# A change to a kernel

A Trainium2 kernel in raw Bass. Each change is traced through the code before it is run; then its result is given, and at the end why.

## The inputs

From the reference program:

~~~python
D_MODEL = 1024
BATCH = 1
SEQ = 512
DEPTH = 2
GRID_W = 64
CTX_LEN = 256
CHUNK = 128
A_HEADS = 4
A_HEAD_DIM = 128
A_W = A_HEADS * A_HEAD_DIM
B_GROUPS = 4
B_GROUP_DIM = 128
B_W = B_GROUPS * B_GROUP_DIM
AB_IN = 3 * A_W + 2 * B_W
AB_OUT = A_W + B_W
C_HEADS = 16
C_KV_HEADS = 4
C_GROUP = C_HEADS // C_KV_HEADS
C_HEAD_DIM = 64
C_Q_W = C_HEADS * C_HEAD_DIM
C_KV_W = C_KV_HEADS * C_HEAD_DIM
C_IN = 2 * C_Q_W + 2 * C_KV_W
WINDOW = 128
Q_BLOCK = 128
ROPE_BASE = 10000.0
NORM_EPS = 1e-6
NEG_INF = -1e30
N_EVEN = (DEPTH + 1) // 2
N_ODD = DEPTH // 2
DEPTH_2 = 1
N_META = 16
SSD_HEAD_DIM = 64
SSD_INNER = D_MODEL
SSD_HEADS = SSD_INNER // SSD_HEAD_DIM
SSD_GROUPS = 2
SSD_STATE = 128
SSD_CONV = 4
SB_HEAD_DIM = 64
SB_WIDTH = D_MODEL
SB_HEADS = SB_WIDTH // SB_HEAD_DIM
MIX_WIDTH = SSD_INNER + SB_WIDTH
D_FF = 256 * ((8 * D_MODEL // 3 + 255) // 256)
FFN_CONV = 3
EPS = 1e-6
XBC_WIDTH = SSD_INNER + 2 * SSD_GROUPS * SSD_STATE
OFF_Z = 0
OFF_XBC = OFF_Z + SSD_INNER
def setup_inputs(seed=0):
    out = dict(first_inputs(seed))
    for name, value in second_inputs(seed + 1).items():
        if name != "x":
            out[name + "_2"] = value
    return out
def setup_inputs(seed=0):
    import zlib
    import numpy as np
    out = dict(_drawn_inputs(seed))
    spreads = {}
    factors = {'ctx': 2.9,
     'norm_g': 5.743,
     'v_norm_g': 8.0,
     'spatial_b': 8.0,
     'sink_logit': 8.0,
     'ssd_conv_b_2': 6.845,
     'ffn_conv_b_2': 8.0}
    for name, (base, spread) in spreads.items():
        noise = np.random.default_rng([zlib.crc32(name.encode()), seed]).standard_normal(out[name].shape)
        drawn = base * np.exp(spread * noise) if base else spread * noise
        out[name] = __import__('jax').numpy.asarray(drawn.astype(out[name].dtype))
    for name, factor in factors.items():
        out[name] = (out[name] * factor).astype(out[name].dtype)
    return out
~~~

## The kernel

This version passes the check below. Parts that the changes do not touch are left out, as marked.

~~~python
from contextlib import ExitStack
import numpy as np
import concourse.bass as bass
from concourse import mybir
ALU = mybir.AluOpType
ACT = mybir.ActivationFunctionType
AX = mybir.AxisListType
F32 = mybir.dt.float32
F32R = mybir.dt.float32r
P = 128
D = 1024
KC = D // P
S = 512
# ... lines 14 to 33 left out
XBC = 1536
XC = XBC // P
# ... lines 36 to 47 left out
STREAM = [("uv", 8, 1), ("ga", 4, 1), ("xb", 4, 1), ("gb", 4, 1), ("wo_ab", 8, 1),
          ("q", 8, 1), ("kv", 4, 1), ("gc", 8, 1), ("wo_c", 8, 1),
          ("dt", 1, 1), ("xbc", 12, 1), ("z", 8, 1), ("sb", 24, 1),
# ... lines 51 to 80 left out
    def wait(self, but=0):
        n = self.n - but
        self.eng.wait_ge(self.sem, n if self.i is None else n + self.i * self.per)
# ... lines 84 to 89 left out
def shape_constants():
    r = np.arange(P)
    ident = np.eye(P)
    tri = (r[:, None] <= r[None, :]) * 1.0
    at_or_after = np.where(r[None, :] >= r[:, None], 0.0, NEG)
    at_or_before = np.where(r[None, :] <= r[:, None], 0.0, NEG)
    before = np.where(r[None, :] < r[:, None], 0.0, NEG)
# ... lines 97 to 108 left out
    odd_ctx = odd[:CTX // 2, 0::S // CTX].copy()
    odd[0], odd_ctx[0] = turns, turns[:CTX]
    seq = np.concatenate([even[:P], even[P:], odd[:P], odd[P:], odd_ctx], 1) / np.sqrt(S)
    parts = {"ident": ident, "tri": tri, "at_or_after": at_or_after, "at_or_before": at_or_before,
# ... lines 113 to 120 left out
def two_blocks(nc, x, c, ctx, c_ctx, norm_g, ada_w, ada_b, w_in_ab, v_norm_g, spatial_w, spatial_b,
# ... lines 122 to 126 left out
    with stack:
# ... lines 128 to 143 left out
        ident = sb("ident", [P, P])
        tri = sb("tri", [P, P])
        at_or_after = sb("at_or_after", [P, P])
        at_or_before = sb("at_or_before", [P, P])
        before = sb("before", [P, P])
        before_meta = sb("before_meta", [P, META])
        ones = sb("ones", [P, P])
# ... lines 151 to 159 left out
        neg_a = sb("neg_a", [P, 16])
# ... lines 161 to 225 left out
        xn_hi, xn_lo, zs, xbc = plan(("xn_hi", [P, KC, T2], F32R), ("xn_lo", [P, KC, T2], F32R),
                                     ("zs", [P, KC, TP]), ("xbc", [P, XC + 1, TP]))
# ... lines 228 to 234 left out
        assert size([P, XC + 1, TP]) <= 2 * size([P, KC, T2])
        ssd_plan = (
            ("xst", [P, XC, P]), ("b_tok", [P, 2, 2 * P]), ("xdt", [P, D]), ("xdd", [P, D]),
            ("seg", [P, 16, P]), ("cexp", [P, 16, P]), ("prev", [P, D]),
            ("dt_t", [P, P]), ("dt_k", [P, 16]), ("adt", [P, 16]), ("acs", [P, 2, 32]), ("dec", [P, 32]), ("cb", [P, 2, P]))
        xst, b_tok, xdt, xdd, seg, cexp, prev, dt_t, dt_k, adt, acs, dec, cb = plan(*ssd_plan, start=mixer)
        ssd_odd = mixer + sum(size(shape) for _, shape in ssd_plan)
        xst_odd, xdt_odd = plan(("xst_odd", [P, XC, P]), ("xdt_odd", [P, D]), start=ssd_odd)
# ... lines 243 to 245 left out
        assert size([P, XC, P]) + size([P, D]) <= size([P, 2, T2]) + size([P, 3, T2])
        xst, xdt = (xst, xst_odd), (xdt, xdt_odd)
# ... lines 248 to 264 left out
        ps = stack.enter_context(nc.psum_tensor("ps", [P, 8 * 512], F32))
        def bank(b, n=1):
            return ps[:, 512 * b:512 * (b + n)]
        gemm_ps = [bank(0, 2), bank(2, 2)]
        pair_ps = [bank(4, 2), bank(6, 2)]
        def sem(name):
            return stack.enter_context(nc.semaphore(name))
        names = """vec_in x_in ctx_in consts_in small_in dft_in vec_turned cols_ready cond_ready x_turned ctx_ready x_ready
# ... lines 273 to 277 left out
            conv_in conv_done dt_e dt_l dt_ready chunk_in chunk_turned chunk_sums chunk_scaled chunk_b chunk_acs acs_sums acs_in dec_in dec_ready
# ... lines 279 to 336 left out
        PRE_ROWS = pair_ps[0][:, PAD:TP]
        FINAL_ROWS = bank(7)
        def rstd_rows(name, c0, n):
            base = NORMS[name][2]
            return pair_ps[0][:, base + c0:base + c0 + n]
        def y0_chunk(k):
            return zT[:, k if k < 4 else 8 + k, :]
        def att_lat(n):
            lo, hi = max(n - 1, 0), min(n + 1, S // P - 1)
            return lo, hi - lo + 1
        STEPS = [(g, c2, n) for g in range(4) for c2 in range(2) for n in range(S // P)]
        NS = len(STEPS)
        PER_PAIR = S // P
        def att_scores(par, w):
            return pair_ps[par][:, CTX - 1:S + w]
        def att_out(st):
# ... lines 353 to 358 stand in the diff
        SBN = 2 * len(SBU)
        SB_PAIRS = 8
        SB_SKEW = 3
        def sb_unit(u):
            m, v = divmod(u, len(SBU))
            par, blk = SBU[v]
            if blk == 0:
                return m, par, blk, 2 * 32, 0, META, u % SB_BUFS
            return m, par, blk, P, META + (blk - 1) * P, META + blk * P, u % SB_BUFS
# ... lines 368 to 386 left out
        def mix_ps(k):
            return (gemm_ps + pair_ps[1:])[MIX_PS[k]]
# ... lines 389 to 420 left out
        FFN_SUMS = pair_ps[1][:, PAD + CUT:TP]
# ... lines 422 to 425 left out
        def _(sp):
            for tile, rows in ((0, [(norm_g, "norm_g"), (ada_b, "ada_b"), (c, "c"), (c_ctx, "c_ctx"),
# ... lines 428 to 432 left out
                if tile == 1:
                    sp.dma_start(ident[:, :], consts[:, 0:P]).then_inc(s["consts_in"], 16)
# ... lines 435 to 456 left out
            for name, dst in (("tri", tri), ("at_or_after", at_or_after),
# ... lines 458 to 529 left out
            stream("xbc", plain(w_in_2, OFF_XBC))
# ... lines 531 to 565 left out
        def _(pool):
            steps = Steps(pool, s["pool_steps"])
            nc.gpsimd.memset(ones[:, :], 1.0).then_inc(s["fill_ready"], 1)
            nc.gpsimd.memset(zeros[:, :], 0.0).then_inc(s["fill_ready"], 1)
            nc.gpsimd.memset(eps[:, :], EPS).then_inc(s["fill_ready"], 1)
            def split(j):
                pool.sem_inc(s["gate"], 1)
# ... lines 573 to 601 left out
            for r, copy in ((at_or_after, masks[:, 0, :]), (at_or_before, masks[:, 1, :]), (ident, ident_r[:, :])):
                staged(nc.gpsimd.tensor_scalar(copy, r[:, :], 1.0, 0.0, ALU.mult, ALU.add))
            for g in range(4):
# ... lines 605 to 610 left out
                for c2 in range(2):
# ... lines 612 to 615 left out
                    pool.sem_inc(s["att_in"], 1)
                    if c2 == 0:
                        pool.wait_ge(s["vtok_ready"], 1)
                        staged(nc.gpsimd.tensor_copy(v_st[:, j, :, :], v_tok[:, :, HEAD * g:HEAD * g + HEAD]))
                        pool.sem_inc(s["att_in"], 1)
# ... lines 621 to 627 left out
            def gate(k):
                staged(nc.gpsimd.tensor_tensor(gated_rows(k), gated_rows(k), xbc[:, k, PAD:TP], ALU.mult))
                pool.sem_inc(s["gated"], 1)
            def gather_square(k, src, total, done):
# ... lines 632 to 636 left out
                pool.sem_inc(done, 1)
# ... lines 638 to 664 left out
        def _(act):
            steps = Steps(act, s["act_steps"])
            def norm_std(name):
                k0, tiles, _, _, _ = NORMS[name]
                act.wait_ge(s["ssq"], k0 + 1)
                nc.scalar.activation(stat[:, 0:len(tiles)], pair_ps[1][:, 0:len(tiles)], ACT.Sqrt,
# ... lines 671 to 685 left out
            def block_squares(name, i, parts, gemm_name=None):
                k0, _, _, sq, _ = NORMS[name]
                for j in range(2):
# ... lines 689 to 692 left out
                    act.sem_inc(s["gate"], 1)
# ... lines 694 to 700 left out
            def norm_hi(name, beside=None):
                _, _, _, _, hp = NORMS[name]
                hi, _, c = OPERAND[name]
                for k in range(KC):
# ... lines 705 to 707 left out
                    for _, c0, n, _, shift in norm_sources(name, k):
                        if shift is None:
                            ins = nc.scalar.copy(hi[:, c + k, c0:c0 + n], hp[:, k % 3, c0:c0 + n])
# ... lines 711 to 733 left out
            act.sem_inc(s_evac[0], 1)
            act.sem_inc(s_evac[1], 1)
            act.sem_inc(s["ada_acc"], ADA_RING)
            act.sem_inc(s["conv_done"], 2)
            act.sem_inc(s["z_evac"], 1)
            act.sem_inc(s["sb_y"], 1)
# ... lines 740 to 743 left out
            nc.scalar.copy(cond_w[:, :, 0:2], cond[:, :, :]).then_inc(s["cond_ready"], 1)
            def take_rows(j):
                act.wait_ge(s["ada_rows"], j + 1)
                nc.scalar.copy(m_rows[:, j * 4 * P:(j + 1) * 4 * P], ada_rows_at(j)).then_inc(s["rows_taken"], 1)
            nc.scalar.preload_act_table_set("sqrt_and_others")
            for k in range(0, KC, 2):
                act.wait_ge(s["x_turned"], KC + k // 2 + 1)
                nc.scalar.copy(ctxT[:, k:k + 2, :].rearrange("p k n -> p (k n)"), bank(k // 2 % 4))\
# ... lines 752 to 765 left out
            def shift_hi(a):
                act.wait_ge(s["mod_ready"], 3 + a)
                nc.scalar.copy(xm_hi[:, 4 * a:4 * a + 4, SX:XM], mod[:, 4 * a:4 * a + 4, :]).then_inc(s["xg_hi"], 1)
# ... lines 769 to 787 left out
            def uv_raw(n):
# ... lines 789 to 791 left out
                nc.scalar.copy(bn[:, 2 * n:2 * n + 2], o[:, SX:XM])
                nc.scalar.copy(zT[:, n, :], o[:, 0:SX]).then_inc(s_evac[b % 2], 1)
# ... lines 794 to 801 left out
            for n in range(UV_EARLY, KC):
                b = BLOCK0["uv"] + n
                act.wait_ge(s["slab_done"], block_done("uv", n + 1))
                nc.scalar.copy(zT[:, n, :], gemm_ps[b % 2][:, 0:SX]).then_inc(s_evac[b % 2], 1)
# ... lines 806 to 811 left out
            def take_pq(g):
# ... lines 813 to 815 left out
                nc.scalar.copy(pq[g % 2][:, :, :], ps[:, 4 * 512:4 * 512 + SX].rearrange("p (t n) -> p t n", t=SX // P // 2))\
                  .then_inc(s["pq_ready"], 1)
            def y0_hi(k):
# ... lines 819 to 824 left out
                nc.scalar.copy(op_hi[:, k, :], y0_chunk(k)).then_inc(s["op_hi"], 1)
# ... lines 826 to 834 left out
            for k in range(KC):
                b = BLOCK0["wo_ab"] + k
                act.wait_ge(s_evac[b % 2], 2 + b // 2)
                if k == 0:
                    nc.scalar.copy(xg_hi[:, :, S:XG], mod[:, 24:24 + KC, :]).then_inc(s["xg_hi"], 1)
# ... lines 840 to 844 left out
            def q_raw(n):
# ... lines 846 to 848 left out
                nc.scalar.copy(bn[:, n:n + 1], o[:, 512 + S // 2:513 + S // 2])
                nc.scalar.copy(two(q_t[:, n, :]), two(o)[:, :, 0:S // 2]).then_inc(s_evac[b % 2], 1)
# ... lines 851 to 855 left out
            for n in range(Q_EARLY, KC):
                b = BLOCK0["q"] + n
                act.wait_ge(s["slab_done"], block_done("q", n + 1))
                nc.scalar.copy(q_t[:, n, :], gemm_ps[b % 2][:, 0:S]).then_inc(s_evac[b % 2], 1)
            evacuate("kv", lambda b: kv_t[:, bass.ds(b, 1), :], wide, ACT.Copy)
            evacuate("gc", lambda b: g_t[:, bass.ds(b, 1), :], narrow, ACT.Silu)
            def sink_column(par, head):
                nc.scalar.copy(att_scores(par, 0)[:, 0:1], sink_raw[:, head:head + 1]).then_inc(s["sink_col"], 1)
# ... lines 864 to 877 left out
            def copy_turned(u):
                act.wait_ge(s["att_out"], NS + u + 1 - PT_BUFS)
                act.wait_ge(s["p_turned"], u + 1)
                nc.scalar.copy(pT[:, u % PT_BUFS, 0:S], bank(0)).then_inc(s["p_copied"], 1)
            def gated_hi(k):
                act.wait_ge(s["att_gate"], PER_PAIR * (k + 1))
                nc.scalar.copy(op_hi[:, k, 0:S], g_t[:, k, :]).then_inc(s["op_hi"], 1)
# ... lines 885 to 901 left out
            for k in range(KC):
                b = BLOCK0["wo_c"] + k
                act.wait_ge(s_evac[b % 2], 2 + b // 2)
                if k == 0:
                    nc.scalar.copy(xp_hi[:, :, 0:META], meta_g[:, :, :]).then_inc(s["xg_hi"], 1)
# ... lines 907 to 915 left out
            evacuate("dt", lambda b: two(xbc[:, XC, PAD:TP]), halves, ACT.Copy)
            act.wait_ge(s["pre_scales"], 1)
            nc.scalar.activation(pre_in[:, 9:18], pre_in[:, 0:9], ACT.Sqrt, bias=eps[:, 0:1]).then_inc(s["pre_sqrt"], 1)
            def xbc_raw(n):
                b = BLOCK0["xbc"] + n
                act.wait_ge(s["slab_done"], block_done("xbc", n + 1))
                nc.scalar.copy(two(xbc[:, n, PAD:TP]), halves(gemm_ps[b % 2])).then_inc(s_evac[b % 2], 1)
            act.wait_ge(s["meta_hp"], 1)
            nc.scalar.copy(xn_hi[:, :, 0:META], meta_n[:, :, :]).then_inc(s["meta_hi"], 1)
            for k in range(KC):
                act.wait_ge(s["hp"], HP0["pre"] + k + 1)
                nc.scalar.copy(xn_hi[:, k, META:T2], hp2[:, k % 3, META:T2]).then_inc(s["op_hi"], 1)
# ... lines 928 to 930 left out
            def conv_silu(b, j):
                act.wait_ge(s["conv_in"], b + 1)
                nc.scalar.activation(xbc[:, bass.ds(b, 1), PAD:TP], conv[:, j:j + 1, :], ACT.Silu)\
                  .then_inc(s["conv_done"], 1)
            g0, b0 = SLAB0["xbc"], BLOCK0["xbc"]
            def xbc_pair(i):
                for j in range(2):
# ... lines 938 to 940 left out
                    nc.scalar.activation(two(conv[:, j, :]), halves(gemm_ps[(b0 + j) % 2]), ACT.Identity,
                                         scale=cols[:, 1, bass.ds(2 * i + (j + XC * 3), 1)],
                                         bias=cols[:, 1, bass.ds(2 * i + (j + VEC_B["conv_b"]), 1)])\
                      .then_inc(s["conv_done"], 1)
                    nc.scalar.copy(two(xbc[:, bass.ds(2 * i + j, 1), PAD:TP].rearrange("p a n -> p (a n)")),
# ... lines 946 to 948 left out
            steps(nc.scalar.activation(neg_a[:, :], a_log[:, :], ACT.Exp))
# ... lines 950 to 957 left out
            with act.Fori(2, XC // 2) as i:
                xbc_pair(i)
            conv_silu(XC - 2, 0)
            act.wait_ge(s["dt_ready"], 1)
            nc.scalar.copy(dt_t[0:16, :], xbc[0:16, XC, 0:P]).then_inc(s["chunk_in"], 1)
            act.wait_ge(s["conv_done"], 2 * XC - 4)
            steps(nc.scalar.copy(xst[0][:, 0:XC - 2, :], xbc[:, 0:XC - 2, 0:P]))
            conv_silu(XC - 1, 1)
            act.wait_ge(s["conv_done"], 2 * XC - 2)
            steps.wait()
            nc.scalar.copy(xst[0][:, XC - 2:XC, :], xbc[:, XC - 2:XC, 0:P]).then_inc(s["chunk_in"], 1)
            g0z = SLAB0["z"]
            def take_z(n):
                act.wait_ge(s["slab_done"], g0z + n + 1)
                nc.scalar.copy(two(zs[:, n, PAD:TP]), halves(gemm_ps[0])).then_inc(s["z_evac"], 1)
            g0 = SLAB0["sb"]
            def take(m, kind, done):
# ... lines 975 to 979 left out
                                                   scale=ATT_SCALE)
                else:
                    ins = nc.scalar.copy(two((ks, vs)[kind - 1][:, m, :]), seg2(gemm_ps[0]))
                ins.then_inc(s["sb_evac"], 1)
            def clear_other(m):
                for half in range(2):
                    h = slice(HEAD * (1 - half), HEAD * (2 - half))
                    nc.scalar.copy(qs[m][h, half, :], zeros[h, 0:1].to_broadcast([HEAD, T2]))
# ... lines 988 to 998 stand in the diff
                                         ACT.Exp).then_inc(s["chunk_e"], 1)
                    if g == 0 and more:
                        chunk_in(i, j + 1)
                    elif g == 0:
                        act.wait_ge(s["ssd_used"], NT)
                        clear_other(0)
                        take(0, 0, g0 + 1)
                if more:
                    take_z(2 * (2 * i + j) + 1)
                else:
                    take(0, 1, g0 + 2)
                act.wait_ge(s["dec_in"], j + 1 + 2 * i)
                nc.scalar.activation(dec[:, :], acs[:, j % 2, :], ACT.Exp).then_inc(s["dec_ready"], 1)
                for g in range(2):
                    act.wait_ge(s["seg_ready"], 2 * j + g + 1 + 4 * i)
                    nc.scalar.activation(seg[:, 8 * g:8 * g + 8, :], seg[:, 8 * g:8 * g + 8, :], ACT.Exp)\
# ... lines 1015 to 1022 stand in the diff
            nc.scalar.activation(zs[:, :, PAD:TP], zs[:, :, PAD:TP], ACT.Silu).then_inc(s["z_silu"], 1)
            nc.scalar.preload_act_table_set("natural_log_exp_and_others")
            act.wait_ge(s["ssd_used"], NT + 1)
            clear_other(1)
            def sb_logs(i, u):
                m, par, blk, nq, q0, nk, buf = sb_unit(u)
                neg = sb_neg[0:nq, buf, 0:nk]
                act.wait_ge(s["sb_in"], SBN * i + u + 1)
# ... lines 1031 to 1033 left out
            def sb_iteration(i, last):
                for u in range(sb_steps(last)):
                    if sb_live(i, u - 2):
# ... lines 1037 to 1040 left out
                        ins = nc.scalar.copy(sb_wT[0:META, buf, 0, 0:nq], w_ps[0:META, 0:nq])
                        if blk:
                            ins = nc.scalar.copy(sb_wT[:, buf, 1:1 + blk, :].rearrange("p a n -> p (a n)"),
# ... lines 1044 to 1049 left out
                    if u in sb_norm(i):
                        j = sb_norm(i)[u]
                        act.wait_ge(s["gated"], sb_norm_chunk(i, j) + 1)
                        act.sem_inc(s["gate"], 1)
# ... lines 1054 to 1068 left out
            def take_mix(k, src):
                nc.scalar.copy(two(mixT[:, k, CUT:T2]), seg3(src)).then_inc(s["mix_a"], 1)
# ... lines 1071 to 1101 left out
            def take_x_tok(k):
                act.wait_ge(s["x_tok_turned"], k + 1)
                nc.scalar.copy(x_tok[:, :, k * P:(k + 1) * P], tok4(X_TOK_PS)).then_inc(s["x_tok_taken"], 1)
# ... lines 1105 to 1123 left out
            with act.Fori(0, FC) as i:
# ... lines 1125 to 1127 left out
                nc.scalar.copy(f_hi[:, bass.ds(i, 1), :], fgl[:, :].unsqueeze(1)).then_inc(s["ffn_hi"], 1)
# ... lines 1129 to 1136 left out
            for b in range(KC):
# ... lines 1138 to 1140 left out
                nc.scalar.copy(fT[:, b % 2, :], gemm_ps[(b0 + b) % 2][:, 0:S]).then_inc(s_evac[(b0 + b) % 2], 1)
# ... lines 1142 to 1146 left out
        def _(dve):
# ... lines 1148 to 1203 left out
            nc.vector.tensor_reduce(group[:, :], ident[:, :].rearrange("p (g c) -> p c g", g=4), AX.X, ALU.add)\
# ... lines 1205 to 1215 left out
            def mod_part(j):
# ... lines 1217 to 1224 left out
                dve.sem_inc(s["mod_ready"], 1)
# ... lines 1226 to 1262 left out
            def ada_products(h, w, acc):
# ... lines 1264 to 1272 left out
                dve.sem_inc(s["ada_acc"], 1)
# ... lines 1274 to 1292 left out
            back = zT[:, 12:16, S - 1:S // 2:-1]
            back_ctx = zT[:, 12:16, SX - 1:S + CTX // 2:-1]
            ones_of = zT[:, 12:16, 0:S + 1:S]
            for r, op in ((0, ALU.add), (1, ALU.subtract)):
                steps(nc.vector.tensor_tensor(folded[:, :, r, 1:S // 2], zT[:, 12:16, 1:S // 2], back, op))
# ... lines 1298 to 1314 left out
            dve.sem_inc(s["mod1_ready"], 1)
# ... lines 1316 to 1349 left out
            for h in range(4):
# ... lines 1351 to 1354 left out
                steps(nc.vector.scalar_tensor_tensor(
                    gmlp[:, :].rearrange("p (t q) -> p t q", t=nt),
                    pair_ps[h % 2][:, 0:SX].rearrange("p (t q) -> p t q", t=nt), col("v_norm", h),
# ... lines 1358 to 1422 left out
            dve.sem_inc(s["rope_ready"], 1)
# ... lines 1424 to 1427 left out
            dve.sem_inc(s["vtok_ready"], 1)
            dve.wait_ge(s["ada_sums"], 2)
            modulation(2 * KC + ADA_L0, ADA_L1, bank(7)[:, 0:2 * ADA_L1].rearrange("p (n c) -> p n c", c=2))
            dve.sem_inc(s["vtok_ready"], 1)
# ... lines 1432 to 1507 left out
            x_ps, y_ps = pair_ps[1][:, 0:4], pair_ps[1][:, 8:13]
# ... lines 1509 to 1541 left out
            dtr = xbc[0:16, XC, PAD:TP]
# ... lines 1543 to 1553 left out
            steps(nc.vector.tensor_scalar(neg_a[:, :], neg_a[:, :], -1.0, None, ALU.mult))
            steps.wait()
            b0 = BLOCK0["xbc"]
            for n in range(XBC_EARLY):
                dve.wait_ge(s_evac[(b0 + n) % 2], 2 + (b0 + n) // 2)
                steps(nc.vector.tensor_tensor(xbc[:, n, PAD:TP], xbc[:, n, PAD:TP], PRE_ROWS, ALU.mult))
            steps(nc.vector.memset(xbc[:, :, 0:PAD], 0.0))
            steps(nc.vector.memset(dt_t[:, :], 0.0))
            steps.wait()
            dve.sem_inc(s["dt_ready"], 1)
            taps = 4
            def convolve(i, j):
                xk = xbc[:, bass.ds(2 * i + j, 1), :]
                def w_col(k):
                    return cols[:, 1, bass.ds(2 * i + (j + XC * k), 1)]
# ... lines 1569 to 1599 left out
                steps.begin(i - 2, 2 * (taps - 1))
                conv_pair(i)
                steps.end(KC // 2 - 1)
            for i in range(1 + KC // 2, XC // 2):
                for j in range(2):
                    convolve(i, j)
            steps.wait()
            dve.wait_ge(s["conv_done"], 2 * XC - 2)
            dve.sem_inc(s["ssd_used"], 1)
# ... lines 1609 to 1620 stand in the diff
                steps.wait()
                dve.sem_inc(s["chunk_scaled"], 1)
            def chunk(i, j, more):
                xst_t, xdt_t, acs_t = xst[j % 2], xdt[j % 2], acs[:, j % 2, :]
                dve.wait_ge(s["chunk_sums"], j + 1 + 2 * i)
                a_ps_cb = pair_ps[1][:, S + P:S + 3 * P].rearrange("p (g l) -> p g l", g=2)
                steps(nc.vector.tensor_tensor(cb[:, :, :], a_ps_cb, tri[:, :].unsqueeze(1).to_broadcast([P, 2, P]),
                                              ALU.mult))
                dve.wait_ge(s["acs_in"], j + 1 + 2 * i)
# ... lines 1630 to 1633 left out
                                            acs_t[:, 8 * g:8 * g + 8].unsqueeze(2).to_broadcast([P, 8, P]),
                                            ALU.subtract).then_inc(s["seg_sub"], 1)
                    dve.wait_ge(s["seg_sub"], 2 * j + g + 1 + 4 * i)
                    nc.vector.tensor_scalar(seg_g, seg_g, 0.0, None, ALU.min).then_inc(s["seg_ready"], 1)
                    c_g = cexp[:, 8 * g:8 * g + 8, :]
                    steps(nc.vector.tensor_tensor(c_g, c_g, xst_t[:, 10 + g:11 + g, :].to_broadcast([P, 8, P]),
                                                  ALU.mult))
                steps(nc.vector.tensor_tensor(acs_t[:, 0:H], acs_t[:, H:2 * H], acs_t[:, 0:H], ALU.subtract))
                steps.wait()
# ... lines 1643 to 1648 stand in the diff
                    steps(nc.vector.tensor_tensor(l_g, l_g, cb[:, g:g + 1, :].to_broadcast([P, 8, P]), ALU.mult))
                dve.wait_ge(s["dec_ready"], j + 1 + 2 * i)
                steps(nc.vector.tensor_tensor(xdd[:, :].rearrange("p (h d) -> p h d", h=H),
                                              xdt_t[:, :].rearrange("p (h d) -> p h d", h=H),
                                              by_head(dec[:, 0:H], HEAD), ALU.mult))
                steps.wait()
                dve.sem_inc(s["ssd_operands"], 1)
                if more:
                    chunk_start(i, j + 1)
                dve.wait_ge(s["ssd_y"], j + 1 + 2 * i)
                ins = nc.vector.tensor_tensor(xbc[:, 0:KC, bass.ds(i * 2 * P + j * P, P)], xst_t[:, 0:KC, :],
                                              pair_ps[0][:, :].rearrange("p (k l) -> p k l", k=KC), ALU.add)
                if not more:
                    ins.then_inc(s["ssd_used"], 1)
                    return
                steps(ins)
                pv = prev[:, :].rearrange("p (h d) -> p h d", h=H)
                steps(nc.vector.tensor_tensor(pv, pv, by_head(dec[:, H:2 * H], HEAD), ALU.mult))
# ... lines 1667 to 1672 stand in the diff
                for j in range(2):
                    chunk(i, j, True)
                steps.end(NT // 2)
            chunk(NT // 2, 0, False)
            dve.wait_ge(s["ssd_used"], NT + 1)
            def sb_start(i, u):
                m, par, blk, nq, q0, nk, buf = sb_unit(u)
                neg, relu_u = (a[0:nq, buf, 0:nk] for a in (sb_neg, sb_relu))
                z_u = sb_bank(u)[0:nq, sb_key0(u):sb_key0(u) + nk]
# ... lines 1682 to 1689 left out
            def sb_iteration(i, last):
                for u in range(sb_steps(last)):
# ... lines 1692 to 1722 left out
                    if u % len(SBU) == 1 and u < SBN:
# ... lines 1724 to 1729 left out
                        dve.sem_inc(s["sb_v"], 1)
# ... lines 1731 to 1740 left out
            sums = pair_ps[1]
# ... lines 1742 to 1779 left out
            nc.vector.scalar_tensor_tensor(mix_n[:, 30:35], pair_ps[1][:, 0:NT], 1.0 / D, mix_n[:, 15:20],
# ... lines 1781 to 1786 left out
            with dve.Fori(0, FC) as i:
# ... lines 1788 to 1811 left out
                dve.sem_inc(s_evac[(b0 + 1) % 2], 1)
# ... lines 1813 to 1816 left out
                dve.sem_inc(s["op_ready"], 1)
                steps.end(FC)
            dve.sem_inc(s["ft_used"], 2)
# ... lines 1820 to 1838 left out
        def _(pe):
            mm = nc.tensor.matmul
            def sums_end(name):
                k0, tiles, _, sq, _ = NORMS[name]
                o = pair_ps[1]
                mm(o[:, 0:len(tiles)], zeros[:, :], zeros[:, 0:len(tiles)], start=True, stop=True)
                pe.wait_ge(s["sq_used"], 8 * k0 + 8)
                for t, (c0, n) in enumerate(tiles):
                    ins = mm(o[0:n, t:t + 1], sq[:, 2, c0:c0 + n], ones[:, 0:1], start=False, stop=True,
                             skip_group_check=True)
                ins.then_inc(s["ssq"], 1)
            def sums_rows(name):
                k0, tiles, _, _, _ = NORMS[name]
                pe.wait_ge(s["rstd"], k0 + 1)
                for t, (c0, n) in enumerate(tiles):
                    ins = mm(rstd_rows(name, c0, n), rstd[0:n, t:t + 1].to_broadcast([n, P]), ident[0:n, 0:n],
# ... lines 1855 to 1901 left out
            def turn_cols(v, o):
                r = VEC_ROWS[v]
                nc.tensor.transpose(o[:, 0:r], vec_in[0:r, v, :], ident[0:r, 0:r]).then_inc(s["vec_turned"], 1)
# ... lines 1905 to 1925 left out
            for k in range(KC):
                if k >= 4:
                    pe.wait_ge(s["x_ready"], k - 3)
                for t in range(S // P):
                    ins = nc.tensor.transpose(bank(k % 4)[:, t * P:(t + 1) * P], x_in[:, t, k * P:(k + 1) * P],
                                              ident[:, :])
                ins.then_inc(s["x_turned"], 1)
            pe.wait_ge(s["ctx_in"], 16 * 2)
            for k in range(0, KC, 2):
                pe.wait_ge(s["x_ready"], 5 + k // 2)
                for a in range(2):
                    for t in range(CTX // P):
                        ins = nc.tensor.transpose(bank(k // 2 % 4)[:, a * CTX + t * P:a * CTX + (t + 1) * P],
                                                  ctx_in[:, t, (k + a) * P:(k + a + 1) * P], ident[:, :])
                ins.then_inc(s["x_turned"], 1)
            pe.wait_ge(s["ctx_ready"], 1)
            for k in range(KC):
                ins = nc.tensor.transpose(bank(0)[:, k * META:(k + 1) * META], meta_in[:, k * P:(k + 1) * P],
                                          ident[0:META, 0:META])
# ... lines 1945 to 1984 left out
            def modulation_sums():
                pe.wait_ge(s["ada_taken"], 1)
                for q in range(4):
                    ins = nc.tensor.transpose(bank(7)[:, 2 * q * ADA_B0:2 * (q + 1) * ADA_B0],
                                              ada_acc[0:2 * ADA_B0, ADA_B0 - 1, 0, q * P:(q + 1) * P],
                                              ident[0:2 * ADA_B0, 0:2 * ADA_B0])
# ... lines 1991 to 2014 left out
            def turn_v(t):
                if t >= 2:
                    pe.wait_ge(s["v_ready"], t - 1)
                for h in range(4):
                    ins = nc.tensor.transpose(bank(7 - t % 2)[:, h * P:(h + 1) * P], zT[:, 4 + h, t * P:(t + 1) * P],
                                              ident[:, :])
# ... lines 2021 to 2047 left out
            for g in range(3):
# ... lines 2049 to 2051 left out
                if g == 2:
                    pe.wait_ge(s["small_in"], SMALL)
                    pe.wait_ge(s["v_ready"], SX // P - 1)
                    for h in range(4):
                        ins = nc.tensor.transpose(bank(7)[:, h * P:(h + 1) * P], sw[:, h, :], ident[:, :])
# ... lines 2057 to 2061 left out
            for h in range(4):
                if h >= 2:
                    pe.wait_ge(s["ya_ready"], h - 1)
                for t in range(SX // P):
                    ins = mm(pair_ps[h % 2][:, t * P:(t + 1) * P], vt[:, t, h * P:(h + 1) * P], swT[:, h, :],
# ... lines 2067 to 2095 left out
            pe.sem_inc(s["att_out"], NS)
# ... lines 2097 to 2100 left out
            for t in range(SX // P):
                for k in range(2):
                    a = 4 * 512 + t * CTX + k * P
                    ins = nc.tensor.transpose(ps[:, a:a + P], kv_t[:, 2 + k, t * P:(t + 1) * P], ident[:, :])
            ins.then_inc(s["vtok_turned"], 1)
            for a in range(ADA_L1):
                for c_ in range(2):
                    ins = mm(bank(7)[:, 2 * a + c_:2 * a + c_ + 1], ada_acc1[:, 0, c_, a * P:(a + 1) * P], ones[:, 0:1],
# ... lines 2109 to 2112 left out
            def score(u):
# ... lines 2114 to 2120 left out
                sc = pair_ps[par]
# ... lines 2122 to 2132 left out
            def turn_probs(u):
# ... lines 2134 to 2139 left out
                for b in range(nb):
                    ins = nc.tensor.transpose(bank(0, 2)[:, b * P:(b + 1) * P],
                                              p_sb[:, u % ATT_BUFS, 1 + b * P:1 + (b + 1) * P], ident[:, :])
                ins.then_inc(s["p_turned"], 1)
            def sum_rows(st):
# ... lines 2145 to 2147 left out
                mm(att_rows(st), recip[:, st % 4, :], ident[:, :], start=True, stop=True).then_inc(s["att_rows"], 1)
# ... lines 2149 to 2187 left out
            o = pair_ps[1]
            mm(o[:, 0:13], zeros[:, :], zeros[:, 0:13], start=True, stop=True)
            for used, c, sq, tiles in (("x_used", 0, sq_y, TILES_X), ("y_used", 8, sq2, TILES_2)):
                pe.wait_ge(s[used], KC)
                for t, (c0, n) in enumerate(tiles):
                    ins = mm(o[0:n, c + t:c + t + 1], sq[:, 2, c0:c0 + n], ones[:, 0:1], start=False, stop=True,
# ... lines 2194 to 2197 left out
            for t, (c0, n) in enumerate(TILES_2):
                ins = mm(PRE_ROWS[:, c0:c0 + n], pre_r[0:n, 4 + t:5 + t].to_broadcast([n, P]), ident[0:n, 0:n],
                         start=True, stop=True)
            ins.then_inc(s["pre_rows"], 1)
            for t, (c0, n) in enumerate(TILES_X):
                ins = mm(FINAL_ROWS[:, c0:c0 + n], pre_r[:, t:t + 1].to_broadcast([P, P]), ident[:, :],
# ... lines 2204 to 2208 left out
            for n in range(XBC_EARLY + 1, XC + 1):
                xbc_slab(n, xn_hi, xn_lo, ready=OP_DONE["y1"] if n == XBC_EARLY + 1 else None)
            all_evacuated(pe, "xbc")
            def slab_chunk(slot, k):
                products(gemm_ps[0], xn_hi, xn_lo, w_hi[:, slot, k:k + 1, :], w_lo[:, slot, k:k + 1, :], 1, k,
                         SEG_2, k == 0, k == KC - 1, k == KC - 1)
            g0z = SLAB0["z"]
            def z_chunks(t, j, k0, k1):
                for k in range(k0, k1):
                    if k == 0:
# ... lines 2219 to 2225 stand in the diff
                    if k == 0:
# ... lines 2227 to 2245 stand in the diff
                                                  acs[:, j % 2, 8 * g + h:8 * g + h + 1].to_broadcast([P, P]),
                                                  ident[:, :])
                    ins.then_inc(s["chunk_acs"], 1)
                def beside(k0, k1):
                    if more:
                        z_chunks(t, 1, k0, k1)
                    else:
                        first_chunks(-2, k0, k1)
# ... lines 2254 to 2259 stand in the diff
                pe.wait_ge(s["ssd_used"], j + 1 + 2 * i)
                for c in range(2):
                    ins = mm(pair_ps[1][:, S + P + c * P:S + 2 * P + c * P], xst_t[:, KC + c, :],
                             xst_t[:, KC + 2 + c, :], start=True, stop=True)
                ins.then_inc(s["chunk_sums"], 1)
                beside(2 if more else 0, 5)
                pe.wait_ge(s["seg_sub"], 2 * j + 1 + 4 * i)
                rows(1)
                beside(5, KC)
                if not more:
# ... lines 2270 to 2277 stand in the diff
                    mm(o, xdt_t[:, h * HEAD:(h + 1) * HEAD], seg[:, h, :], start=True, stop=False)
                    ins = mm(o, prev[:, h * HEAD:(h + 1) * HEAD], cexp[:, h, :], start=False, stop=True)
                ins.then_inc(s["ssd_y"], 1)
# ... lines 2281 to 2291 stand in the diff
            chunk(NT // 2, 0, False)
            g0 = SLAB0["sb"]
            def sb_chunk(i, g, k):
                if k == 0:
                    pe.wait_ge(s["split"], g0 + 3 + g + 1 + 6 * i)
                    if g % 3:
                        pe.wait_ge(s["sb_evac"], 3 + g + 6 * i)
                    else:
# ... lines 2300 to 2302 left out
            def sb_scores(i, u):
# ... lines 2304 to 2313 left out
                if blk == 0:
                    pe.sem_inc(s["gate"], 1)
# ... lines 2316 to 2345 left out
            def sb_iteration(i, last):
                first = isinstance(i, int) and i == 0
                chunk = 0 if first else -4
                for u in range(sb_steps(last)):
# ... lines 2350 to 2362 left out
                    if u % len(SBU) == 1 and u < SBN:
                        m = u // len(SBU)
                        pe.wait_ge(s["sb_evac"], 3 * m + 3 + 6 * i)
                        for t in range(NT):
                            n, c0 = (META, 0) if t == 0 else (P, META + (t - 1) * P)
                            ins = nc.tensor.transpose(gemm_ps[0][0:n, t * P:(t + 1) * P], vs[:, m, c0:c0 + n],
                                                      ident[:, :])
                        ins.then_inc(s["sb_vt"], 1)
                    if sb_live(i, u - 1):
# ... lines 2372 to 2374 left out
                        if blk == 0:
                            pe.sem_inc(s["gate"], 1)
                        for t in range(blk + 1):
                            n, c0 = (META, 0) if t == 0 else (P, META + (t - 1) * P)
                            at_ = sb_tile(u - 1, t)
                            ins = nc.tensor.transpose(o[0:n, at_:at_ + nq], sb_sum[0:nq, buf, c0:c0 + n],
                                                      ident[0:nq, 0:nq])
# ... lines 2382 to 2384 left out
                    if sb_live(i, u - 2) and sb_outputs(u - 2):
# ... lines 2386 to 2388 left out
                        if blk == 0:
                            pe.wait_ge(s["sb_v"], 2 * i + m + 1)
                            pe.sem_inc(s["gate"], 1)
# ... lines 2392 to 2411 left out
            sums = pair_ps[1]
            def mix_sum(c, src):
                for t, (c0, n) in enumerate(TILES_3):
                    ins = mm(sums[0:n, c + t:c + t + 1], src[:, c0:c0 + n], ones[:, 0:1], start=False, stop=True,
# ... lines 2416 to 2426 left out
            for t, (c0, n) in enumerate(TILES_3):
                ins = mm(rstd_rows("sbn", c0, n), mix_n[0:n, 25 + t:26 + t].to_broadcast([n, P]), ident[0:n, 0:n],
# ... lines 2429 to 2443 left out
            def turn_x_tok(k):
                if k:
                    pe.wait_ge(s["x_tok_taken"], k)
                for t in range(S // P):
                    ins = nc.tensor.transpose(X_TOK_PS[:, t * P:(t + 1) * P],
                                              xT[:, k, META + t * P:META + (t + 1) * P], ident[:, :])
                ins.then_inc(s["x_tok_turned"], 1)
            def ffn_sums(k):
# ... lines 2452 to 2454 left out
                for c0, c1 in ((0, split_at), (split_at, T3)):
                    ins = mm(FFN_SUMS[:, c0:c1], ones[:, :], sq[:, k % 2, CUT + c0:CUT + c1], start=(k == 0),
                             stop=(k == KC - 1))
                ins.then_inc(s["sq_used"], 1)
                if k == KC - 1:
                    pe.wait_ge(s["sq_used"], 8 * k0 + KC)
                    pe.sem_inc(s["ssq"], 1)
# ... lines 2462 to 2468 left out
            def turn_f(i, jb):
# ... lines 2470 to 2478 left out
                for t in range(S // P):
                    ins = nc.tensor.transpose(ft_ps(1 - jb)[:, t * P:(t + 1) * P], fT[:, 1 - jb, t * P:(t + 1) * P],
                                              ident[:, :])
# ... lines 2482 to 2514 left out
~~~

## The check

Each version is built for the chip and then run in the instruction-level simulator with its race detector on. The run must end, and the outputs must be finite and agree with the reference within bounds. A version can fail by a data race, a semaphore race, a deadlock, NaN or inf, wrong values, a read of memory that it has not written, or a refusal by the build. The simulator fills memory that was never written with NaN and refuses most reads of bytes that still belong to an earlier tile.

## Change 1, to the kernel above

~~~diff
--- before.py
+++ after.py
@@ -353,6 +353,7 @@
             return bank(2 + st % 2)[:, 0:P]
         def att_rows(st):
             return bank(2 + st % 2)[:, P:2 * P]
+        ACS_SUMS = pair_ps[1][:, S + 3 * P:S + 3 * P + 32]
         def att_lasts(u):
             return sum(att_lat(STEPS[w // 2][2])[1] == 3 for w in range(u))
         SBU = [(0, 0)] + [(par, blk) for blk in range(1, NT) for par in range(2)]
@@ -988,11 +989,12 @@
             def chunk_in(i, j):
                 act.wait_ge(s["ssd_used"], max(j, 1) + 2 * i)
                 back = bass.ds(i * 2 * P + j * P, P)
+                nc.scalar.copy(dt_t[0:16, :], xbc[0:16, XC, back]).then_inc(s["chunk_in"], 1)
                 nc.scalar.copy(xst[j % 2][:, :, :], xbc[:, 0:XC, back]).then_inc(s["chunk_in"], 1)
-                nc.scalar.copy(dt_t[0:16, :], xbc[0:16, XC, back]).then_inc(s["chunk_in"], 1)
+            def take_sums(i, j):
+                act.wait_ge(s["acs_sums"], j + 1 + 2 * i)
+                nc.scalar.copy(acs[:, j % 2, :], ACS_SUMS).then_inc(s["acs_in"], 1)
             def chunk(i, j, more):
-                act.wait_ge(s["acs_sums"], j + 1 + 2 * i)
-                nc.scalar.copy(acs[:, j % 2, :], bank(2)[:, 0:32]).then_inc(s["acs_in"], 1)
                 for g in range(2):
                     act.wait_ge(s["chunk_acs"], 2 * j + g + 1 + 4 * i)
                     nc.scalar.activation(cexp[:, 8 * g:8 * g + 8, :].rearrange("p h l -> p (h l)"), bank(2, 2),
@@ -1015,8 +1017,11 @@
                       .then_inc(s["seg_e"], 1)
                 if more and 2 * i + j < NT - 2:
                     take_z(2 * (2 * i + j) + 2)
+                if more:
+                    take_sums(i, j + 1)
             nc.scalar.preload_act_table_set("natural_log_exp_and_others")
             take_z(0)
+            take_sums(0, 0)
             for t in range(NT):
                 chunk(t // 2, t % 2, t < NT - 1)
             act.wait_ge(s["z_evac"], KC + 1)
@@ -1609,12 +1614,16 @@
             H = 16
             def by_head(ap, n):
                 return ap.unsqueeze(2).to_broadcast([P, H, n])
+            def chunk_steps(i, j):
+                dve.wait_ge(s["chunk_turned"], 2 * j + 1 + 4 * i)
+                steps(nc.vector.tensor_copy(dt_k[:, :], pair_ps[1][:, S:S + H]))
+                steps.wait()
+                steps(nc.vector.tensor_tensor(adt[:, :], dt_k[:, :], neg_a[:, :], ALU.mult))
+                steps.wait()
+                dve.sem_inc(s["chunk_scaled"], 1)
             def chunk_start(i, j):
-                dve.wait_ge(s["chunk_turned"], j + 1 + 2 * i)
-                steps(nc.vector.tensor_copy(dt_k[:, :], pair_ps[1][:, 2 * P:2 * P + H]))
+                dve.wait_ge(s["chunk_turned"], 2 * j + 2 + 4 * i)
                 nc.vector.tensor_copy(b_tok[:, j % 2, :], pair_ps[1][:, 0:2 * P]).then_inc(s["chunk_b"], 1)
-                steps.wait()
-                steps(nc.vector.tensor_tensor(adt[:, :], dt_k[:, :], neg_a[:, :], ALU.mult))
                 steps(nc.vector.tensor_tensor(xdt[j % 2][:, :].rearrange("p (h d) -> p h d", h=H),
                                               bank(2, 2).rearrange("p (h d) -> p h d", h=H),
                                               by_head(dt_k[:, :], HEAD), ALU.mult))
@@ -1643,6 +1652,8 @@
                 dve.sem_inc(s["dec_in"], 1)
                 steps(nc.vector.tensor_tensor(xst_t[:, 0:KC, :], xst_t[:, 0:KC, :],
                                               skip[:, :].unsqueeze(2).to_broadcast([P, KC, P]), ALU.mult))
+                if more:
+                    chunk_steps(i, j + 1)
                 for g in range(2):
                     l_g = seg[:, 8 * g:8 * g + 8, :]
                     dve.wait_ge(s["seg_e"], 2 * j + g + 1 + 4 * i)
@@ -1667,6 +1678,7 @@
                 steps.wait()
                 dve.wait_ge(s["ssd_state"], j + 1 + 2 * i)
                 nc.vector.tensor_tensor(prev[:, :], prev[:, :], pair_ps[1][:, :], ALU.add).then_inc(s["ssd_used"], 1)
+            chunk_steps(0, 0)
             chunk_start(0, 0)
             with dve.Fori(0, NT // 2) as i:
                 steps.begin(i, 2 * 13)
@@ -2219,7 +2231,6 @@
                         pe.wait_ge(s["split"], g0z + j + 1 + 2 * t)
                         pe.wait_ge(s["z_evac"], j + 1 + 2 * t)
                     slab_chunk((g0z + j) % 2, k)
-            z_chunks(0, 0, 0, KC)
             H = 16
             def first_chunks(g, k0, k1):
                 for k in range(k0, k1):
@@ -2227,19 +2238,23 @@
                         pe.wait_ge(s["split"], SLAB0["sb"] + 3 + g + 1)
                         pe.wait_ge(s["sb_evac"], 3 + g)
                     slab_chunk((SLAB0["sb"] + 3 + g) % 2, k)
+            def turn_steps(i, j):
+                pe.wait_ge(s["chunk_in"], 2 * j + 1 + 4 * i)
+                nc.tensor.transpose(pair_ps[1][:, S:S + P], dt_t[:, :], ident[:, :])\
+                    .then_inc(s["chunk_turned"], 1)
+            def running_sums(i, j):
+                pe.wait_ge(s["chunk_scaled"], 2 * j + 1 + 4 * i)
+                mm(ACS_SUMS[:, 0:H], tri[:, :], adt[:, :], start=True, stop=True)
+                mm(ACS_SUMS[:, H:2 * H], ones[:, :], adt[:, :], start=True, stop=True).then_inc(s["acs_sums"], 1)
             def chunk_turn(i, j):
                 pe.wait_ge(s["chunk_in"], 2 * j + 2 + 4 * i)
                 for k in range(KC):
                     nc.tensor.transpose(bank(2, 2)[:, k * P:(k + 1) * P], xst[j % 2][:, k, :], ident[:, :])
                 for g in range(2):
-                    nc.tensor.transpose(pair_ps[1][:, g * P:(g + 1) * P], xst[j % 2][:, KC + g, :], ident[:, :])
-                nc.tensor.transpose(pair_ps[1][:, 2 * P:3 * P], dt_t[:, :], ident[:, :])\
-                    .then_inc(s["chunk_turned"], 1)
+                    ins = nc.tensor.transpose(pair_ps[1][:, g * P:(g + 1) * P], xst[j % 2][:, KC + g, :], ident[:, :])
+                ins.then_inc(s["chunk_turned"], 1)
             def chunk(i, j, more):
                 xst_t, xdt_t, t = xst[j % 2], xdt[j % 2], 2 * i + j
-                pe.wait_ge(s["chunk_scaled"], j + 1 + 2 * i)
-                mm(bank(2)[:, 0:H], tri[:, :], adt[:, :], start=True, stop=True)
-                mm(bank(2)[:, H:2 * H], ones[:, :], adt[:, :], start=True, stop=True).then_inc(s["acs_sums"], 1)
                 def rows(g):
                     for h in range(8):
                         ins = nc.tensor.transpose(bank(2, 2)[:, h * P:(h + 1) * P],
@@ -2254,6 +2269,7 @@
                 if more:
                     beside(0, 1)
                 pe.wait_ge(s["acs_in"], j + 1 + 2 * i)
+                pe.wait_ge(s["chunk_scaled"], 2 * j + 2 + 4 * i)
                 rows(0)
                 if more:
                     beside(1, 2)
@@ -2270,8 +2286,11 @@
                     first_chunks(-1, 0, KC)
                 else:
                     pe.wait_ge(s["seg_sub"], 2 * j + 2 + 4 * i)
+                    turn_steps(i, j + 1)
                     chunk_turn(i, j + 1)
-                    z_chunks(t, 2, 0, KC)
+                    z_chunks(t, 2, 0, 6)
+                    running_sums(i, j + 1)
+                    z_chunks(t, 2, 6, KC)
                 pe.wait_ge(s["ssd_operands"], j + 1 + 2 * i)
                 for h in range(H):
                     o = pair_ps[0][HEAD * (h % 2):HEAD * (h % 2) + HEAD, (h // 2) * P:(h // 2 + 1) * P]
@@ -2281,11 +2300,16 @@
                 if not more:
                     return
                 pe.wait_ge(s["chunk_b"], j + 2 + 2 * i)
+                pe.wait_ge(s["acs_in"], j + 2 + 2 * i)
                 for g in range(2):
                     ins = mm(pair_ps[1][:, g * S:(g + 1) * S], b_tok[:, j % 2, g * P:(g + 1) * P],
                              xdd[:, g * S:(g + 1) * S], start=True, stop=True)
                 ins.then_inc(s["ssd_state"], 1)
+            z_chunks(0, 0, 0, 6)
+            turn_steps(0, 0)
+            z_chunks(0, 0, 6, KC)
             chunk_turn(0, 0)
+            running_sums(0, 0)
             with pe.Fori(0, NT // 2) as i:
                 for j in range(2):
                     chunk(i, j, True)
~~~

### Trace

1. Hunks in order.
 - `ACS_SUMS = pair_ps[1][:, S+3P : S+3P+32]`: bank 7, columns 384 to 415 (it was bank 2, columns 0 to 31).
 - ACT `chunk_in`: the `dt_t` copy now precedes the `xst` copy, both increment `chunk_in`. The new `take_sums` copies `ACS_SUMS` to `acs[:, j%2]`.
 - ACT `chunk`: calls `take_sums(i, j+1)` at its end. `take_sums(0,0)` follows `take_z(0)`.
 - DVE: `chunk_steps` (`dt_k`, `adt`, one `chunk_scaled`) is split from `chunk_start` (`b_tok`, `xdt`, another `chunk_scaled`). It runs after the skip product and once before the loop.
 - PE: `turn_steps` transposes `dt_t` to bank 7 columns 0 to 127. `running_sums` writes `ACS_SUMS`. `chunk_turn` keeps banks 2, 3 and 6. `chunk_turned`, `chunk_scaled` now count two per chunk.
 - PE `chunk`: new waits on `chunk_scaled` before `rows(0)` and on `acs_in` before the state products. `z_chunks` is split at k=6, and the first slab moves below the definitions.

2. Semaphore numbers, with t = 2i+j.
 - `chunk_in`: the prologue copies `dt_t` first (1), then the last `xst` piece (2). The reordered `chunk_in` gives `dt_t` 2t+1 and `xst` 2t+2. `turn_steps` waits 2t+1, `chunk_turn` 2t+2. ACT is strict FIFO, so the odd value belongs to `dt_t`.
 - `chunk_turned`: `turn_steps` gives 2t+1, `chunk_turn` 2t+2, both from PE, whose matmuls complete in program order. DVE waits match.
 - `chunk_scaled`: 2t+1, 2t+2. With NT=5 (528 positions) the last chunk, i=2 j=0, waits 10, and five pairs give 10.
 - `acs_in`: t+1 per chunk. The state product of chunk t waits t+2, supplied by `take_sums` for t+1. Since it lies after `if not more: return`, chunk 4 does not wait for a sixth. All counts agree.

3. Does `steps.begin(i, 2 * 13)` still hold? `chunk_start` had three tracked steps (`dt_k`, `adt`, `xdt`). Now two are in `chunk_steps` and one in `chunk_start`, each called once per chunk in the loop and once before it. The total is unchanged.

4. Could the prologue deadlock? PE runs z slab 0 for k 0 to 5, then waits `chunk_in` 1. ACT gives 1 and 2 before `take_z(0)`. PE finishes the slab, turns `xst`, and waits `chunk_scaled` 1. DVE gives it after `chunk_turned` 1, with no wait on ACT's later work. ACT finishes `take_z(0)` and meets `acs_sums` 1. The chain closes.

5. Could a middle chunk, t=1, deadlock? PE: acs_in 2, chunk_scaled 4, `rows(0)`, cb, `rows(1)`, rest of z slab 3, seg_sub 4, `turn_steps` (chunk_in 5), `chunk_turn` (6).
 - `chunk_in(0,2)` on ACT sits after the first cexp and needs `ssd_used` 2, which chunk 0's `prev` add supplies.
 - PE then does `z_chunks(t,2,0,6)` for slab 4, whose `z_evac` 5 comes from `take_z(3)`; slab 3 is already complete.
 - `running_sums` waits chunk_scaled 5. DVE reaches `chunk_steps` after `sem_inc(s["dec_in"], 1)` and before the `seg_e` wait, so it needs only chunk_turned 5.
 - ACT's `take_z(4)` needs slab 4, completed after `running_sums`; `take_sums` follows. ACT issued its `seg_e` exponentials earlier, so DVE proceeds to `ssd_operands`, and PE's state wait on `acs_in` 3 is met.
 No cycle.

6. Last transitions. At t=3 `take_z` is skipped (3 < 3 is false), while slab 8, the first sb slab, is formed with `z_evac` 9 = 1+8 from `take_z(7)`. ACT goes directly to `take_sums` for chunk 4, which needs `running_sums` in the middle of that slab. It then takes the slab in chunk 4 after `ssd_used` NT=5, chunk 3's add. This ends too.

7. Is bank 7 safe? `turn_steps(t+1)` writes it after `seg_sub` 2t+2. DVE's cb read of bank 7 is earlier in the same FIFO queue than those subtractions, so it is finished. ACT's `take_sums(t)` read finished before PE passed `acs_in` t+1.
 While DVE reads `pair_ps[1][:, S:S+H]`, PE writes only banks 2, 3, 6 and gemm bank 0 and its pair, until `running_sums`, which waits for the `chunk_scaled` issued after `steps.wait()`.
 ACT then reads `ACS_SUMS`; DVE meanwhile touches banks 2, 3 and 6. PE's next write of bank 7 is the state, held by the new `pe.wait_ge(s["acs_in"], j + 2 + 2 * i)`. The `prev` add follows `ssd_state`, and the next cb waits `ssd_used`. No pair overlaps.

8. Do the start flags damage anything? `running_sums` uses `start=True` twice in bank 7. By the Trainium skill's PSUM page, `first_mm` clears bits over the bank, not data, and no accumulation group is open there. The results survive.

9. First use of bank 7: `FINAL_ROWS` may still be read when `turn_steps(0,0)` writes. The readers are in omitted lines. What is printed: ACT copies `dt_t` after `conv_silu(XC - 2, 0)`, which waits `conv_in` 11. By then DVE has passed all of `conv_pair` and is at convolution 11 at most; the old first write of bank 7 came after `ssd_used` 1, only that convolution later. No printed line reads bank 7 in that gap.

10. Banks 2 and 3: the start-of-chunk `chunk_scaled` wait was removed, and `rows(0)` now has `2 * j + 2 + 4 * i`, after the `xdt` read. `beside(0, 1)` ahead of it writes only the gemm bank. Bank 6: `chunk_b` still precedes the state.

11. SBUF reuse.
 - `dt_t` is rewritten after ACT saw `chunk_acs` of chunk t, later on PE than `turn_steps(t)`.
 - `adt` is rewritten after DVE's `acs_in` wait, behind PE's sums.
 - `dt_k` is rewritten after the `xdt` product and several `steps.wait()`; `chunk_start` reads it behind the one in `chunk_steps`.
 - `acs[(t+1)%2]` was last used in chunk t-1: PE rows (behind `chunk_acs`), DVE's subtraction (behind `dec_in`), and ACT's own exponential, whose `dec_ready` DVE awaited before chunk t's `dec_in`. All are ordered.

12. Operands: fp32 transposes into PSUM, ACT and DVE reads of PSUM, one PSUM input each; columns 384 to 416 fit the 512-column bank.

13. Weighing: no fault follows from the printed lines. The riskiest new access is PE's use of bank 7 for `dt` and the sums between the cb read and the state; `seg_sub`, `chunk_scaled` and `acs_in` close it. The unseen `FINAL_ROWS` readers leave a small doubt. The forecast is a pass.

Verdict before the run: it passes the check (chance of passing: 88 in 100).

### Result

The version passed the check. It also gave the right result on a Trainium2 chip.

## Why change 1 passed

A near version failed with a data race:

~~~text
PsumBankConflict: PSUM bank conflict (core 0): PE WRITE(ps) and the earlier DVE READ(ps) both use PSUM bank 6, partitions 0-31, and nothing orders them: the earlier instruction is DVE instruction #802 and engine PE is only synchronized with DVE instructions through #801.
Prior Instruction I-5176 : DVE TensorCopy wait:S[s_chunk_turned]>=1 out=[dt.float32@dt_k_149_set:[[16, 128], [1, 16]]] in=[dt.float32@ps_set+3328:[[4096, 128], [1, 16]]]  update:S[s_dve_steps]++1
[cut]
~~~

From that version to this one:

~~~diff
--- before.py
+++ after.py
@@ -354,5 +354,5 @@
         def att_rows(st):
             return bank(2 + st % 2)[:, P:2 * P]
-        ACS_SUMS = pair_ps[1][:, 3 * P:3 * P + 32]
+        ACS_SUMS = pair_ps[1][:, S + 3 * P:S + 3 * P + 32]
         def att_lasts(u):
             return sum(att_lat(STEPS[w // 2][2])[1] == 3 for w in range(u))
@@ -1617,5 +1617,5 @@
             def chunk_steps(i, j):
                 dve.wait_ge(s["chunk_turned"], 2 * j + 1 + 4 * i)
-                steps(nc.vector.tensor_copy(dt_k[:, :], pair_ps[1][:, 2 * P:2 * P + H]))
+                steps(nc.vector.tensor_copy(dt_k[:, :], pair_ps[1][:, S:S + H]))
                 steps.wait()
                 steps(nc.vector.tensor_tensor(adt[:, :], dt_k[:, :], neg_a[:, :], ALU.mult))
@@ -2241,5 +2241,5 @@
             def turn_steps(i, j):
                 pe.wait_ge(s["chunk_in"], 2 * j + 1 + 4 * i)
-                nc.tensor.transpose(pair_ps[1][:, 2 * P:3 * P], dt_t[:, :], ident[:, :])\
+                nc.tensor.transpose(pair_ps[1][:, S:S + P], dt_t[:, :], ident[:, :])\
                     .then_inc(s["chunk_turned"], 1)
             def running_sums(i, j):
~~~

The place that could break most easily is the early copy of the turned `dt`. After `turn_steps`, PE goes to `chunk_turn`: at once in the loop, and after the rest of z slab 0 before it. Its wait on `chunk_in` orders it behind ACT's copies, not behind DVE's read. So PE may write while DVE runs `steps(nc.vector.tensor_copy(dt_k[:, :], pair_ps[1][:, S:S + H]))`.

What keeps this right is the place: columns `S:S + P` of `pair_ps[1]` are bank 7, and `chunk_turn` writes banks 2, 3 and 6. PE next writes bank 7 in `running_sums`, behind `pe.wait_ge(s["chunk_scaled"], 2 * j + 1 + 4 * i)`, which DVE raises after the copy.

In the near version the read was at `2 * P`. The message's `ps_set+3328` is 6·512 + 256, so bank 6, column 256. Its wait `S[s_chunk_turned]>=1` marks the first chunk. The PE write is not named; by the printed order it is `chunk_turn(0, 0)` transposing into columns 0 to 255 of bank 6, PE's only write of that bank between `turn_steps(0, 0)` and the `chunk_scaled` wait. PE had synchronized only through DVE #801, and the read was #802.

The deciding rule is in the message and on the skill's PSUM page: two engines collide on the same bank and 32-partition quadrant, even at disjoint columns. The near version on a chip: not run.

The trace in hindsight. Step 7 decided it: during the `dt_k` read, PE writes "only banks 2, 3, 6" and the gemm banks, until the `chunk_scaled` wait. That is exactly the pair the near version lost.

Step 7 leaves out that DVE may also read banks 4 and 5, the `y` products, while ACT reads `ACS_SUMS`; neither is bank 7, so its conclusion stands.

Recounted: `chunk_scaled` reaches 10 for the last chunk, `z_evac` 9 comes from `take_z(7)`, and the tracked steps of a chunk come to 13, matching `2 * 13`, if the `c_g` product counts twice; its loop over `g` is inferred, as its head lies in the cut lines 1630 to 1633.

Step 9 rested on left-out lines, the readers of `FINAL_ROWS`. The simulator pass shows no conflict there under its checker; the run on the chip gave the right result as well.

To carry over. When a change lets a second engine read a PSUM result before the producer's next writes, list those writes by bank up to the producer's next wait on the reader, since disjoint columns of one bank still collide.
